# A change to a kernel

A Trainium2 kernel in raw Bass. Each change is traced through the code before it is run; then its result is given, and at the end why.

## The inputs

From the reference program:

~~~python
D_MODEL = 1024
BATCH = 1
SEQ = 1024
DEPTH = 2
ML_HEADS = 4
ML_DK = 64
ML_DV = 128
ML_CHUNK = 64
CONV_K = 4
GLA_HEADS = 4
GLA_DK = 64
GLA_DV = 128
GLA_CHUNK = 64
GLA_LOWRANK = 16
GLA_TAU = 16.0
ML_QK_W = ML_HEADS * ML_DK
ML_V_W = ML_HEADS * ML_DV
GLA_QK_W = GLA_HEADS * GLA_DK
GLA_V_W = GLA_HEADS * GLA_DV
AB_SPLITS = (2 * ML_QK_W, ML_V_W, ML_V_W, ML_HEADS, ML_HEADS, GLA_QK_W, GLA_QK_W, GLA_V_W, GLA_V_W, GLA_LOWRANK)
AB_IN = sum(AB_SPLITS)
AB_OUT = ML_V_W + GLA_V_W
SWA_Q_HEADS = 16
SWA_KV_HEADS = 2
SWA_HEAD_DIM = 64
SWA_GROUP = SWA_Q_HEADS // SWA_KV_HEADS
WINDOW = 128
ROT_DIM = SWA_HEAD_DIM // 4
ROPE_THETA = 500000.0
QKV_W = (SWA_Q_HEADS + 2 * SWA_KV_HEADS) * SWA_HEAD_DIM
N_GROUPS = 4
EXPERTS_PER_GROUP = 8
N_EXPERTS = N_GROUPS * EXPERTS_PER_GROUP
TOP_K = 2
D_FF_EXPERT = 512
MOE_BLOCK = 128
EPS = 1e-6
kernel_name = "hybrid_mlstm_gla_swa_hmoe"
F32 = jnp.float32
~~~

The reference program's inputs, by name, type and shape:

~~~text
x: float32 [1, 1024, 1024]
positions: int32 [1, 1024]
mix_norm: float32 [2, 1024]
ffn_norm: float32 [2, 1024]
final_norm: float32 [1024]
ab_w_in: float32 [1, 1024, 3096]
ab_conv_w: float32 [1, 4, 512]
ab_conv_b: float32 [1, 512]
ml_igate_b: float32 [1, 4]
ml_fgate_b: float32 [1, 4]
ml_head_norm: float32 [1, 512]
gla_w_lr_up: float32 [1, 16, 256]
gla_gate_b: float32 [1, 256]
gla_head_norm: float32 [1, 512]
ab_w_out: float32 [1, 1024, 1024]
swa_w_qkv: float32 [1, 1024, 1280]
swa_b_qkv: float32 [1, 1280]
swa_sinks: float32 [1, 16]
swa_w_o: float32 [1, 1024, 1024]
swa_b_o: float32 [1, 1024]
router_group_w: float32 [2, 1024, 4]
router_group_b: float32 [2, 4]
router_expert_w: float32 [2, 1024, 32]
router_expert_b: float32 [2, 32]
expert_w_gate: float32 [2, 32, 1024, 512]
expert_w_up: float32 [2, 32, 1024, 512]
expert_w_down: float32 [2, 32, 512, 1024]
~~~

## The kernel

This version passes the check below. Parts that the changes do not touch are left out, as marked.

~~~python
from contextlib import ExitStack
import concourse.bass as bass
from concourse import mybir
F32 = mybir.dt.float32
F32R = mybir.dt.float32r
I32 = mybir.dt.int32
U32 = mybir.dt.uint32
ALU = mybir.AluOpType
ACT = mybir.ActivationFunctionType
AX = mybir.AxisListType
ds = bass.ds
P = 128
BANK = 512
# ... lines 14 to 20 left out
Q_HEADS, KV_HEADS, HEAD_DIM, WINDOW = 16, 2, 64, 128
# ... lines 22 to 24 left out
N_EXPERTS = N_GROUPS * PER_GROUP
# ... lines 26 to 30 left out
class Memory:
# ... lines 32 to 41 left out
    def sb(self, name, shape, dtype=F32):
        return self.ctx.enter_context(self.nc.sbuf_tensor(f"{self.prefix}_{name}", shape, dtype))
    def ps(self, name, shape, dtype=F32):
        return self.ctx.enter_context(self.nc.psum_tensor(f"{self.prefix}_{name}", shape, dtype))
    def sem(self, name):
        self.sems.append(self.nc.alloc_semaphore(f"{self.prefix}_{name}"))
        return self.sems[-1]
# ... lines 49 to 67 left out
        self.both, self.before = (exact[:, at:at + 128].rearrange("p (t e) -> p t e", t=4) for at in (768, 896))
        self.made, self.masked, self.flags = y[:, 0:256], y[:, 256:288], y[:, 288:320]
# ... lines 70 to 97 left out
        last = v.tensor_scalar(R.before[:, 0], R.hot[:, 0, 0], 0.0, None, ALU.mult)
    else:
        last = v.tensor_tensor(R.before[:, t % 4], R.before[:, (t - 1) % 4].bitcast(F32), R.both[:, (t - 1) % 4].bitcast(F32), ALU.add)
# ... lines 101 to 121 left out
        last = v.tensor_scalar(R.slot_hot[:, k], c["iota"][:], R.slot[:, k:k + 1], None, ALU.is_equal)
# ... lines 123 to 125 left out
        last = mm(entered, R.slot_hot[:, k], R.block_hot[:, k].rearrange("p l n -> p (l n)"), start=(k == 0), stop=(k == 1))
# ... lines 127 to 148 left out
def split_tensor(mem, name, shape):
    return mem.sb(f"{name}_hi", shape, F32R), mem.sb(f"{name}_lo", shape, F32R)
class FirstExpert:
    def __init__(self, mem, layer):
        self.hi_ready = mem.sem(f"first{layer}_hi_ready")
        self.gathered = [mem.sem(f"first{layer}_gathered{j}") for j in range(2)]
# ... lines 155 to 163 left out
            mem.sb("pad", [P, 5 * 2048])
            self.x_rows = [mem.sb(f"x_rows{j}", [P, 1024]) for j in range(2)]
def experts(nc, keeper, c, A, layer, R, logits, weight, u_rows, y_rows, raw, raw_ready, over, after, ahead):
    E, UNITS, RAW, SPLIT = N_EXPERTS, 12, len(raw), 4
    last_pair = E // 2 - 1
    by_partition = lambda name: A[name][layer].rearrange("e (p a k) n -> e a p k n", p=P, a=2)
    w_gate, w_up = by_partition("expert_w_gate"), by_partition("expert_w_up")
    w_down = A["expert_w_down"][layer].rearrange("e (a k p) n -> e a p k n", p=P, a=2)
    with ExitStack() as ctx:
        mem = Memory(nc, ctx, f"exp{layer}", keeper)
# ... lines 174 to 176 left out
        x_hi, x_lo = split_tensor(mem, "x", [P, 8, P])
        split = [(ahead.w_hi[u] if u < 2 else hi, lo) for u, (hi, lo) in enumerate(split)]
        x_rows = ahead.x_rows
        weighted, tiles = layer == 1, 8 if layer == 1 else 1
# ... lines 181 to 183 left out
        (last_hi, last_lo), hot = split_tensor(mem, "last", [P, 1024]), mem.sb("hot", [P, 8, P], F32R)
# ... lines 185 to 190 left out
        gate_out, up_out = mem.ps("gate_out", [P, BANK]), mem.ps("up_out", [P, BANK])
        hid_turned, y_out = mem.ps("hid_turned", [P, 4, P]), mem.ps("y_out", [P, 1024])
        first_turned, first_hi, first_lo = (mem.sem(x) for x in ("first_turned", "first_hi", "first_lo"))
        zeroed, shifted, powered, diag_made, spread = (mem.sem(x) for x in ("zeroed", "shifted", "powered", "diag_made", "spread"))
        last_hi_made, last_made = mem.sem("last_hi_made"), mem.sem("last_made")
        gathered, scattered = ahead.gathered, [mem.sem(f"scattered{j}") for j in range(2)]
        lo_ready = [mem.sem(f"lo_ready{s}") for s in range(SPLIT)]
        unit_done, x_turned_s, x_hi_s, x_cols_s, silu_done, hid_ready, hid_turned_s, hid_hi_s, hid_cols_s, y_copied, y_free = (
            mem.sem(x) for x in ("unit_done", "x_turned", "x_hi", "x_cols", "silu_done", "hid_ready",
# ... lines 200 to 207 left out
        def sync(sp):
            def load(unit, src):
                s = raw_slot(unit)
                sp.wait_ge(lo_ready[split_slot((0, unit[1] - RAW))], lo_count((unit[0], unit[1] - RAW)))
                dst = raw[s][:].rearrange("p (k n) -> p k n", k=src.shape[1])
                sp.dma_start(dst, src).then_inc(raw_ready[s], 16)
            def gate_of(e, pair, u):
                for half in range(2):
                    load((pair, u + half), w_gate[e, half])
            def up_then_down(e, pair, u):
                for half in range(2):
                    load((pair, u + half), w_up[e, half])
                for half in range(2):
                    load((pair, u + 2 + half), w_down[e - 1, half])
            over.sync(sp)
            after.sync_early(sp)
            with sp.Fori(0, last_pair) as pair:
                for q in range(2):
# ... lines 226 to 232 stand in the diff
            pool.sem_inc(y_free, 1)
            def scatter(e):
                pool.wait_ge(y_copied, e + 2)
                pool.indirect_dma_start(y_rows, bass.IndirectOffsetOnAxis(ap=rows_y[:, e:e + 1], axis=0), y[e % 2][:], None,
                                        bounds_check=2047, oob_is_err=False).then_inc(scattered[e % 2], 16)
            def finish(e):
                pool.wait_ge(scattered[e % 2], 16 * (e // 2) + 16 + 16 * (e % 2))
                pool.sem_inc(y_free, 1)
            def gather(e):
                if e >= 2:
# ... lines 243 to 249 left out
            pool.indirect_dma_start(y_rows, bass.IndirectOffsetOnAxis(ap=rows_y[:, E - 1:E], axis=0), y[1][:], None,
# ... lines 251 to 253 left out
            for e in range(E - 1):
# ... lines 255 to 258 left out
                if e + 4 < E:
# ... lines 260 to 262 left out
            if not weighted:
                after.until_first_tile(pool)
                scatter(E - 1)
        def tensor(pe):
# ... lines 267 to 271 left out
                    last = nc.tensor.transpose(x_turned[:, k], x_rows[j][:, k * P:(k + 1) * P], c["ident"][:])
                last.then_inc(x_turned_s, 1)
            def multiply(unit, x_parts, k0, K, outs, first, last_unit):
                s = split_slot(unit)
                pe.wait_ge(lo_ready[s], lo_count(unit))
                w_hi, w_lo = (part[:].rearrange("p (k n) -> p k n", k=K) for part in split[s])
                hi, lo = x_parts
                for k in range(K):
                    for n, out in enumerate(outs):
                        cols = slice(n * BANK, (n + 1) * BANK)
                        for t, (x, w) in enumerate(((hi, w_hi), (hi, w_lo), (lo, w_hi))):
                            last = nc.tensor.matmul(out, x[:, k0 + k], w[:, k, cols], start=(first and k == 0 and t == 0),
                                                    stop=(last_unit and k == K - 1 and t == 2))
                last.then_inc(unit_done, 1)
            def gate_up(e, unit):
                pair, u = unit
                pe.wait_ge(x_cols_s, e + 1)
                pe.wait_ge(hid_ready, e + 1)
                for m, out in enumerate((gate_out, up_out)):
                    for half in range(2):
                        multiply((pair, u + 2 * m + half), (x_hi, x_lo), 4 * half, 4, [out[:]], half == 0, half == 1)
            def down_of(e, unit):
                pair, u = unit
                pe.wait_ge(hid_cols_s, e + 1)
                pe.wait_ge(y_copied, e + 1)
                for half in range(2):
                    multiply((pair, u + half), (hid_hi, hid_lo), 2 * half, 2, [y_out[:, 0:BANK], y_out[:, BANK:]], half == 0, half == 1)
            def turn_hid(e):
                pe.wait_ge(hid_ready, e + 2)
                for k in range(4):
                    last = nc.tensor.transpose(hid_turned[:, k], hid[:, k * P:(k + 1) * P], c["ident"][:])
                last.then_inc(hid_turned_s, 1)
            x_diag = [last_parts[:, half * BANK:(half + 1) * BANK] for half in range(2)]
            def spread_weights():
                pe.wait_ge(diag_made, 1)
# ... lines 307 to 312 left out
            for half in range(2):
                for k in range(4 * half, 4 * half + 4):
                    last = nc.tensor.transpose(x_turned[:, k], x_rows[0][:, k * P:(k + 1) * P], c["ident"][:])
                last.then_inc((first_turned, x_turned_s)[half], 1)
            pe.wait_ge(hid_ready, 1)
            for m, out in enumerate((gate_out, up_out)):
                for half in range(2):
                    if m == 0:
                        pe.wait_ge((first_lo, x_cols_s)[half], 1)
                    elif half == 1:
                        turn_x(1, 1, 0)
                    multiply((-1, 8 + 2 * m + half), (x_hi, x_lo), 4 * half, 4, [out[:]], half == 0, half == 1)
            turn_hid(0)
            if weighted:
                spread_weights()
            with pe.Fori(0, last_pair) as pair:
                for q in range(2):
                    e = 2 * pair + 1 + q
                    gate_up(e, (pair, 6 * q))
# ... lines 332 to 339 stand in the diff
            def make_hi(unit):
                act.wait_ge(raw_ready[raw_slot(unit)], loaded_count(unit))
                act.wait_ge(unit_done, number(unit) + 1)
                nc.scalar.activation(split[split_slot(unit)][0][:], raw[raw_slot(unit)][:], ACT.Copy).then_inc(hi_ready, 1)
            def x_high(e):
                act.wait_ge(x_turned_s, e + 1)
                nc.scalar.activation(x_hi[:], x_turned[:], ACT.Copy).then_inc(x_hi_s, 1)
            def silu_of(e, gate_unit):
                act.wait_ge(unit_done, done_count(gate_unit))
                act.wait_ge(hid_ready, e + 1)
                nc.scalar.activation(silu[:], gate_out[:], ACT.Silu).then_inc(silu_done, 1)
            def hid_high(e):
                act.wait_ge(hid_turned_s, e + 2)
                nc.scalar.activation(hid_hi[:], hid_turned[:], ACT.Copy).then_inc(hid_hi_s, 1)
            def copy_y(e, j, down_unit):
                act.wait_ge(unit_done, done_count(down_unit))
                act.wait_ge(y_free, e + 1)
                nc.scalar.activation(y[j][:], y_out[:], ACT.Copy).then_inc(y_copied, 1)
# ... lines 358 to 361 left out
            for half, (turned, done) in enumerate(((first_turned, first_hi), (x_turned_s, x_hi_s))):
                act.wait_ge(turned, 1)
                nc.scalar.activation(x_hi[:, 4 * half:4 * half + 4], x_turned[:, 4 * half:4 * half + 4], ACT.Copy).then_inc(done, 1)
            for u in range(10, 13):
                make_hi((-1, u))
# ... lines 367 to 369 left out
            make_hi((-1, 13))
            hid_high(0)
            make_hi((-1, 14))
            with act.Fori(0, last_pair) as pair:
                for q in range(2):
                    e, u = 2 * pair + 1 + q, 6 * q
                    make_hi((pair, u + 3))
                    make_hi((pair, u + 4))
                    silu_of(e, (pair, u + 1))
                    make_hi((pair, u + 5))
                    make_hi((pair, u + 6))
                    make_hi((pair, u + 7))
                    x_high(e + 1)
                    make_hi((pair, u + 8))
                    copy_y(e - 1, q, (pair, u + 5))
                    hid_high(e)
# ... lines 386 to 394 stand in the diff
            nc.scalar.activation(last_hi[:], y_out[:], ACT.Copy, scale=w_slot[:] if weighted else 1.0).then_inc(last_hi_made, 1)
            if not weighted:
                act.wait_ge(last_made, 1)
                copy_y(E - 1, 1, (last_pair, 7))
        def vector(dve):
            for s in range(SPLIT):
                dve.sem_inc(lo_ready[s], 1)
            dve.sem_inc(hid_ready, 1)
            def make_lo(unit):
                dve.wait_ge(hi_ready, number(unit) + 1)
                hi, lo = split[split_slot(unit)]
                nc.vector.tensor_tensor(lo[:], raw[raw_slot(unit)][:], hi[:].bitcast(F32), ALU.subtract).then_inc(lo_ready[split_slot(unit)], 1)
            def x_low(e):
                dve.wait_ge(x_hi_s, e + 1)
                nc.vector.tensor_tensor(x_lo[:], x_turned[:], x_hi[:].bitcast(F32), ALU.subtract).then_inc(x_cols_s, 1)
            def silu_times_up(e, up_unit):
                dve.wait_ge(unit_done, done_count(up_unit))
                dve.wait_ge(silu_done, e + 1)
                dve.wait_ge(hid_turned_s, e + 1)
                nc.vector.tensor_tensor(hid[:], silu[:], up_out[:], ALU.mult).then_inc(hid_ready, 1)
# ... lines 415 to 423 left out
            make_lo((-1, 8))
            make_lo((-1, 9))
            for half, (made, done) in enumerate(((first_hi, first_lo), (x_hi_s, x_cols_s))):
                part = slice(4 * half, 4 * half + 4)
                dve.wait_ge(made, 1)
                v.tensor_tensor(x_lo[:, part], x_turned[:, part], x_hi[:, part].bitcast(F32), ALU.subtract).then_inc(done, 1)
            v.memset(y[1][:], 0.0).then_inc(zeroed, 1)
            make_lo((-1, 10))
            make_lo((-1, 11))
# ... lines 433 to 439 left out
            v.tensor_copy(token[:], rows_u[:, E - 1:E])
            dve.drain()
            v.tensor_tensor(weight[:, 1], weight[:, 0], top[:, 1], ALU.mult)
            v.tensor_scalar(tokens[:], c["limits"][:, 0:8], -1.0, token[:], ALU.mult, ALU.add)
            dve.drain()
            v.tensor_tensor(late[:], weight[:], R.late[:], ALU.mult)
            dve.drain()
            v.tensor_tensor(w_last[:], late[:, 0], late[:, 1], ALU.add)
            if weighted:
                dve.drain()
                v.tensor_tensor(last_parts[:].rearrange("p (t n) -> p t n", t=8), bc(c["ident"][:], 1, 8), bc(w_last[:], 2, P), ALU.mult)\
                    .then_inc(diag_made, 1)
            make_lo((-1, 12))
            silu_times_up(0, (-1, 11))
            x_low(1)
            make_lo((-1, 13))
            hid_low(0)
            make_lo((-1, 14))
            if not weighted:
                dve.sem_inc(y_copied, 1)
            make_lo((0, 3))
            for t in range(tiles):
                v.tensor_scalar(hot[:, t], c["iota"][:], tokens[:, t:t + 1], None, ALU.is_equal)
            if weighted:
# ... lines 464 to 468 left out
            with dve.Fori(0, last_pair) as pair:
                for q in range(2):
                    e, u = 2 * pair + 1 + q, 6 * q
                    for ahead in range(4, 7):
                        make_lo((pair, u + ahead))
                    silu_times_up(e, (pair, u + 3))
                    x_low(e + 1)
                    make_lo((pair, u + 7))
                    make_lo((pair, u + 8))
                    hid_low(e)
# ... lines 479 to 486 stand in the diff
            if weighted:
                last = v.scalar_tensor_tensor(last_lo[:], y_out[:], w_slot[:], last_hi[:].bitcast(F32), ALU.mult, ALU.subtract)
            else:
                last = v.tensor_tensor(last_lo[:], y_out[:], last_hi[:].bitcast(F32), ALU.subtract)
            last.then_inc(last_made, 1)
        def until_last_rows(engine):
            engine.wait_ge(last_made, 1)
        def multiply_last(t, outs, first):
            for out, cols in zip(outs, (slice(0, BANK), slice(BANK, 1024))):
                for n, part in enumerate((last_hi, last_lo)):
                    last = nc.tensor.matmul(out, hot[:, t], part[:, cols], start=(first and n == 0), stop=(n == 1))
            return last
        def until_rows_stored(engine):
            engine.wait_ge(scattered[0], 16 * (E // 2))
            engine.wait_ge(scattered[1], 16 * (E // 2))
        def until_all_stored(engine):
            engine.wait_ge(scattered[1], 16 * (E // 2) + 16)
        def until_last_unit(engine, u):
            engine.wait_ge(unit_done, done_count((last_pair, u)))
        def until_slot_read(engine, s):
            u = {0: 2, 1: 3, 2: 4, 3: 5, 4: 6, 5: 7}[s]
            engine.wait_ge(lo_ready[split_slot((0, u))], lo_count((last_pair, u)))
    X = Stage()
    X.sync, X.gpsimd, X.tensor, X.scalar, X.vector = sync, gpsimd, tensor, scalar, vector
    X.w_last, X.multiply_last, X.until_last_rows, X.until_rows_stored, X.until_all_stored, X.until_last_unit, X.until_slot_read = (
        w_last, multiply_last, until_last_rows, until_rows_stored, until_all_stored, until_last_unit, until_slot_read)
    return X
def experts_over(nc, keeper, c, A, layer, R, u_rows, y_rows):
    w_gate = A["expert_w_gate"][layer].rearrange("e (p k) n -> e p k n", p=P)
    w_up = A["expert_w_up"][layer].rearrange("e (p k) n -> e p k n", p=P)
    w_down = A["expert_w_down"][layer].rearrange("e (k p) n -> e p k n", p=P)
    E = N_EXPERTS
    with ExitStack() as ctx:
        mem = Memory(nc, ctx, f"over{layer}", keeper)
# ... lines 521 to 524 left out
        mem.sb("pad", [P, 7 * BANK])
        gate, down = mem.sb("gate", [P, 8, BANK]), mem.sb("down", [P, 4, 1024])
        idx_u, idx_y = mem.sb("idx_u", [P, 1], I32), mem.sb("idx_y", [P, 1], I32)
        x_turned, gate_out, up_out = mem.ps("x_turned", [P, 8, P]), mem.ps("gate_out", [P, BANK]), mem.ps("up_out", [P, BANK])
        hid_turned, y_out = mem.ps("hid_turned", [P, 4, P]), mem.ps("y_out", [P, 1024])
        names = ("weights", "gathered", "x_turned_", "x_cols_", "multiplied", "silued", "hid_", "hid_turned_", "hid_cols_", "y_made", "y_copied", "scattered", "stored", "ended")
        s = {n: mem.sem(n) for n in names}
        def each_block(engine, body, first=None, last=None):
# ... lines 533 to 549 left out
        def gpsimd(pool):
            def clear():
                nc.gpsimd.memset(x_rows[:], 0.0)
                pool.sem_inc(s["stored"], 1)
# ... lines 554 to 556 left out
            def body(b, e):
# ... lines 558 to 567 left out
                pool.sem_inc(s["stored"], 1)
# ... lines 569 to 574 left out
                    last = nc.tensor.transpose(x_turned[:, k], x_rows[:, k * P:(k + 1) * P], c["ident"][:])
# ... lines 576 to 584 left out
                    last = nc.tensor.transpose(hid_turned[:, k], hid[:, k * P:(k + 1) * P], c["ident"][:])
# ... lines 586 to 593 left out
        def scalar(act):
            def body(b, e):
                act.wait_ge(s["multiplied"], b + 1)
                nc.scalar.activation(silu[:], gate_out[:], ACT.Silu).then_inc(s["silued"], 1)
                act.wait_ge(s["y_made"], b + 2)
                act.wait_ge(s["stored"], b + 1)
                nc.scalar.activation(y[:], y_out[:], ACT.Copy).then_inc(s["y_copied"], 1)
            each_block(act, body)
        def vector(dve):
            def body(b, e):
# ... lines 604 to 608 left out
                nc.vector.tensor_tensor(hid[:], silu[:], up_out[:], ALU.mult).then_inc(s["hid_"], 1)
# ... lines 610 to 615 left out
def load_first_units(sp, A, layer, raw, raw_ready, slots=range(6)):
    for m, (name, e) in enumerate((("expert_w_gate", 0), ("expert_w_up", 0), ("expert_w_gate", 1))):
        src = A[name][layer, e].rearrange("(p a k) n -> a p k n", p=P, a=2)
        for half in range(2):
# ... lines 620 to 715 left out
def layer0(nc, c, A, h, row_loads, const_loads, logits, router, gate_rows, u_rows, R, raw_ring, ring_ready, ahead):
    T, SLOTS, RAW, UNITS = 8, 3, 3, 9
    with ExitStack() as ctx:
        ahead.place(nc, 0, None)
        mem = Memory(nc, ctx, "l0")
# ... lines 721 to 730 left out
            first.sb("pad", [P, 8, 1024])
# ... lines 732 to 753 left out
        rows, junk = [gqk[:, j] for j in range(2)], gqk[:, 2]
# ... lines 755 to 757 left out
        grow, shrink, acc = h[:, 3:5], h[:, 5:7], h[:, 7]
# ... lines 759 to 772 left out
        root, scale, square = mem.sb("root", [P, T]), mem.sb("scale", [P, T]), c["causal_add"]
# ... lines 774 to 802 left out
        s = {n: mem.sem(n) for n in names}
        x_ready, raw_ready, w_ready, gates_ready, x_back, stored, gates_kept = ([mem.sem(f"{n}{j}") for j in range(k)] for n, k in (
# ... lines 805 to 815 left out
        with nc.Block() as block:
            @block.sync
            def _(sp):
# ... lines 819 to 845 left out
                def load_w(k):
                    sp.wait_ge(s["made"], 40 + 2 * (k // 2) + 2)
# ... lines 848 to 864 left out
                sp.dma_start(gain_row[:], broadcast_row(A["ffn_norm"][0], P)).then_inc(s["gain_ready"], 16)
                load_x_again(0)
                load_x_again(1)
                for t in range(T):
# ... lines 869 to 871 left out
                    sp.dma_start(u_rows[t * P:(t + 1) * P, :], slots[:, (t if t + 1 < T else T) % SLOTS]).then_inc(stored[t % SLOTS], 16)
                    if t + 2 < T:
                        load_x_again(t + 2)
                    if t + SLOTS < T:
                        sp.wait_ge(stored[t % SLOTS], 16 * (t // SLOTS + 1))
# ... lines 877 to 881 left out
                for j, n in enumerate((3, 3, 2)):
                    sp.wait_ge(stored[j], 16 * n)
                sp.wait_ge(s["consts_ready"], 16 * len(const_loads))
            @block.gpsimd
            def _(pool):
# ... lines 887 to 902 left out
                g.tensor_tensor(shifted[:].rearrange("p t h s -> p (t h) s"), bc(c["ident"][:], 1, 32),
                                bc(r[:].rearrange("p t h -> p (t h)"), 2, P), ALU.mult).then_inc(s["diag_made"], 1)
# ... lines 905 to 911 left out
                def end_keys(t):
# ... lines 913 to 915 left out
                    if t == 1:
                        pool.wait_ge(s["made"], 40)
# ... lines 918 to 933 left out
                pool.wait_ge(stored[0], 48)
# ... lines 935 to 937 left out
            def _(pe):
                mm = nc.tensor.matmul
# ... lines 940 to 945 left out
                        last = nc.tensor.transpose(x_turned[t % 2][:, k], rows[t % 2][:, k * P:(k + 1) * P], c["ident"][:])
# ... lines 947 to 956 left out
                def group_part(g, k):
# ... lines 958 to 975 left out
                    for j in range(2):
# ... lines 977 to 983 left out
                        if k == 7:
                            last.then_inc(s["made"], 1)
# ... lines 986 to 990 left out
                        last = nc.tensor.transpose(bank(5)[:, 8 * t:8 * t + 8], if_cols[:, span(t)], c["ident"][32:40, 32:40])
# ... lines 992 to 1000 left out
                def cumulate():
                    pe.wait_ge(s["logf_made"], 1)
                    mm(bank(5)[:, 0:32], c["tri"][:], logf[:].rearrange("p t h -> p (t h)"), start=True, stop=True).then_inc(s["cum_made"], 1)
                def spread_r(t):
                    pe.wait_ge(s["diag_made"], 1)
                    if t >= 2:
                        pe.wait_ge(s["spread_taken"], t - 1)
                    mm(bank(6 + t % 2), c["ones"][:], shifted[:, t], start=True, stop=True).then_inc(s["spread_made"], 1)
# ... lines 1009 to 1017 left out
                def carry(t):
                    pe.wait_ge(s["m_made"], t + 1)
                    pe.wait_ge(s["spread_taken"], T)
                    mm(bank(6)[:, 0:4], c["last_row"][:], carried[:, t], start=True, stop=True).then_inc(s["m_carried"], 1)
                def last_m():
                    pe.wait_ge(s["big_m_made"], 1)
                    mm(bank(7)[:, 0:32], c["last_row"][:], big_m[:].rearrange("p t h -> p (t h)"), start=True, stop=True).then_inc(s["last_made"], 1)
# ... lines 1025 to 1047 left out
                        nc.tensor.transpose(C_[:, a * P:(a + 1) * P], qk[:, 2 + a, span(t)], c["ident"][:])
                    for a in range(2):
                        last = nc.tensor.transpose(C_[:, 256 + a * P:256 + (a + 1) * P], k_end[t % 2][:, a], c["ident"][:])
# ... lines 1051 to 1055 left out
                        last = nc.tensor.transpose(C_[:, j * P:(j + 1) * P], prob[:, j * P:(j + 1) * P], c["ident"][:])
# ... lines 1057 to 1127 left out
                        last = nc.tensor.transpose(out_bank(u, half)[:, (k % 4) * P:(k % 4 + 1) * P], h[:, u, k * P:(k + 1) * P], c["ident"][:])
# ... lines 1129 to 1161 left out
                        last = nc.tensor.transpose(row_bank(u, half)[:, (k % 4) * P:(k % 4 + 1) * P], h[:, u, k * P:(k + 1) * P], c["ident"][:])
# ... lines 1163 to 1176 left out
                def rank(t):
                    pe.wait_ge(s["chosen"], t + 1)
                    rank_tokens(mm, c, R, logits, t, ranks_at(t)).then_inc(s["ranked"], 1)
                def enter(t):
                    pe.wait_ge(s["marked"], t + 1)
                    enter_tokens(mm, R, entered_at(t)).then_inc(s["entered"], 1)
                def count():
                    mm(counted, c["ones_exact"][:], R.both[:, (T - 1) % 4], start=True, stop=False)
                    mm(counted, c["ones_exact"][:], R.before[:, (T - 1) % 4], start=False, stop=True).then_inc(s["counted"], 1)
# ... lines 1186 to 1272 left out
                nc.tensor.transpose(bank(0)[:, 0:60], c["channel_rows"][:], c["ident"][0:60, 0:60]).then_inc(s["by_channel_turned"], 1)
# ... lines 1274 to 1313 left out
            def _(act):
# ... lines 1315 to 1318 left out
                def x_root(t):
# ... lines 1320 to 1322 left out
                    a.activation(root[:, t:t + 1], c["sums"][:, t:t + 1], ACT.Sqrt, bias=c["eps"][:], scale=1.0 / 1024).then_inc(s["rooted"], 1)
                def u_high(t):
                    act.wait_ge(s["turned_u"], t + 1)
                    a.activation(u_hi[:, t], x_turned[t % 2], ACT.Copy).then_inc(s["u_hi_made"], 1)
                def unit_high(i):
                    before = i - UNITS
# ... lines 1329 to 1331 left out
                    if before >= 0 and before % 8 == 7:
                        act.wait_ge(s["made"], before + 1)
                    elif before >= 0:
                        act.wait_ge(s["unit_done"], 7 * (before // 8) + before % 8 + 1)
                    a.activation(unit_hi[:, place(i)], raw[i % RAW][:], ACT.Copy, scale=c["mix_gain0"][:, i % 8:i % 8 + 1]).then_inc(s["unit_hi_made"], 1)
                def copy_small(half):
# ... lines 1338 to 1341 left out
                    a.activation(lowrank[0:LOWRANK, half * BANK:(half + 1) * BANK], x[0:LOWRANK], ACT.Copy).then_inc(s["small_copied"], 1)
# ... lines 1343 to 1545 left out
            def _(dve):
# ... lines 1547 to 1795 left out
                def normed_rows(u):
                    if u == 0:
                        dve.wait_ge(s["gain_ready"], 16)
# ... lines 1799 to 1802 left out
                last_rows = chunks(slots[:, T % SLOTS])
                def gain_last_rows():
                    dve.wait_ge(stored[T % SLOTS], 32)
# ... lines 1806 to 1916 left out
def layer1(nc, keeper, before, c, A, h, weight, y_rows, logits, router, u_rows, R, raw_ring, ring_ready, S, ahead):
    n_q, n_kv, half = Q_HEADS * HEAD_DIM, KV_HEADS * HEAD_DIM, ROT // 2
    n_qk, n_heads = n_q + n_kv, Q_HEADS + KV_HEADS
    GROUPS, PER, T = 4, 4, 8
# ... lines 1921 to 1923 left out
    with ExitStack() as ctx:
# ... lines 1925 to 1927 left out
            first.sb("before", [P, 5 * 2048])
            o_hi, o_lo = split_tensor(first, "o", [P, 8, P])
        mem = Memory(nc, ctx, "l1", keeper)
# ... lines 1931 to 1945 left out
        mem.sb("pad", [P, 256])
# ... lines 1947 to 1956 left out
        root, scale, neg_sinks = mem.sb("root", [P, T]), mem.sb("scale", [P, T]), mem.sb("neg_sinks", [P, Q_HEADS])
# ... lines 1958 to 1983 left out
        s = {n: mem.sem(n) for n in names}
        w_ready, y_ready, stored = ([mem.sem(f"{n}{j}") for j in range(k)] for n, k in (("w_ready", 4), ("y_ready", 3), ("stored", 3)))
# ... lines 1986 to 2007 left out
        def until_first_tile(pool):
            pool.wait_ge(y_ready[0], 16)
# ... lines 2010 to 2039 left out
        def sync(sp):
            def load_y(t):
# ... lines 2042 to 2045 left out
                elif t >= 3:
                    sp.wait_ge(s["combined"], t - 1)
                sp.dma_start(y[y_slot(t)], y_rows[256 * t:256 * t + 256, :].rearrange("(p k) d -> p k d", k=2)).then_inc(y_ready[y_slot(t)], 16)
# ... lines 2049 to 2068 left out
            sp.dma_start(row_a[:, 0:1024], broadcast_row(A["ffn_norm"][1], P)).then_inc(s["gain_ready"], 16)
            for t in range(T):
                sp.wait_ge(s["r_rows_made"], t + 1)
                sp.dma_start(u_rows[t * P:(t + 1) * P, :], r_rows[t]).then_inc(stored[t % 3], 16)
                if t == 4:
                    sp.wait_ge(s["o_turned"], 12)
                    for j, n in enumerate((2, 2, 1)):
                        sp.wait_ge(stored[j], 16 * n)
# ... lines 2077 to 2083 left out
            for j, n in enumerate((3, 3, 2)):
                sp.wait_ge(stored[j], 16 * n)
        def gpsimd(pool):
# ... lines 2087 to 2108 left out
            for t in range(T):
# ... lines 2110 to 2113 left out
                pool.wait_ge(s["rooted"], t + 1)
# ... lines 2115 to 2118 left out
            pool.wait_ge(stored[2], 32)
            g.memset(ahead.x_rows[0][:], 0.0)
            pool.wait_ge(stored[0], 48)
            g.memset(ahead.x_rows[1][:], 0.0)
            pool.drain()
        def tensor(pe):
            def turn_u(t):
                pe.wait_ge(s["combined"], t + 1)
# ... lines 2127 to 2129 left out
                    last = nc.tensor.transpose(turned[:, k], h[:, t, k * P:(k + 1) * P], c["ident"][:])
                last.then_inc(s["u_turned"], 1)
            def split_product(out_cols, hi, lo, w_done, part=range(8)):
                for k in part:
                    if w_done is not None:
                        pe.wait_ge(s["w_split"], w_done + k // 2)
                    for b in range(2):
                        cols = slice(b * BANK, (b + 1) * BANK)
# ... lines 2138 to 2140 left out
            def last_rows(t):
                before.until_last_rows(pe)
                before.multiply_last(t, [proj[0][:, 0:BANK], proj[0][:, BANK:]], True).then_inc(s["last_in"], 1)
# ... lines 2144 to 2173 left out
                    last = nc.tensor.transpose(turned[:, k], q[:, 0, k * P:(k + 1) * P], c["ident"][:])
                last.then_inc(s["q_turned"], 1)
            def turn_k(t, dst):
# ... lines 2177 to 2179 left out
                nc.tensor.transpose(dst, q[:, t, n_q:n_qk], c["ident"][:]).then_inc(s["k_turned"], 1)
# ... lines 2181 to 2208 left out
                        last = nc.tensor.transpose(turned[:, 2 * i + b if n else i], p_of[:, i, b], c["ident"][:])
# ... lines 2210 to 2242 left out
                    last = nc.tensor.transpose(Q_[:, (k % 4) * P:(k % 4 + 1) * P], q[:, u, k * P:(k + 1) * P], c["ident"][:])
                last.then_inc(s["o_turned"], 1)
            def project_out(u, b, first, end):
                cols = slice(b * BANK, (b + 1) * BANK)
# ... lines 2247 to 2267 left out
                    last = nc.tensor.transpose(Q_[:, (k % 4) * P:(k % 4 + 1) * P], h[:, u, k * P:(k + 1) * P], c["ident"][:])
# ... lines 2269 to 2284 left out
            def count():
                nc.tensor.matmul(counted, c["ones_exact"][:], R.both[:, (T - 1) % 4], start=True, stop=False)
                nc.tensor.matmul(counted, c["ones_exact"][:], R.before[:, (T - 1) % 4], start=False, stop=True).then_inc(s["counted"], 1)
# ... lines 2288 to 2367 left out
        def scalar(act):
            a = nc.scalar
            def root_of(t):
                act.wait_ge(s["combined"], t + 1)
                a.activation(squares, h[:, t], ACT.Square, accum_out=c["sums"][:, t:t + 1])
                act.drain()
                a.activation(root[:, t:t + 1], c["sums"][:, t:t + 1], ACT.Sqrt, bias=c["eps"][:], scale=1.0 / 1024).then_inc(s["rooted"], 1)
            def u_high(t):
# ... lines 2376 to 2378 left out
                a.activation(u_hi[t % 2], turned[:], ACT.Copy).then_inc(s["hi_made"], 1)
            def u_copy(t):
# ... lines 2381 to 2383 left out
                a.activation(u_cols, turned[:], ACT.Copy).then_inc(s["f_made"], 1)
            def w_o_high(k):
                act.wait_ge(w_ready[k // 2], 32)
                a.activation(w_hi[:, k], w_raw[:, k], ACT.Copy).then_inc(s["w_hi_made"], 1)
# ... lines 2388 to 2394 left out
            def copy_turned(G):
# ... lines 2396 to 2399 left out
                a.activation(prob_t[:, 0:n * P].rearrange("p (k q) -> p k q", k=n), turned[:, 0:n], ACT.Copy).then_inc(s["prob_copied"], 1)
            def out_high(u, half):
# ... lines 2402 to 2404 left out
                a.activation(o_hi[:, 4 * half:4 * half + 4], four(Q_), ACT.Copy).then_inc(s["o_hi_made"], 1)
            def h_root(u):
# ... lines 2407 to 2409 left out
                a.activation(root[:, u:u + 1], c["sums"][:, u:u + 1], ACT.Sqrt, bias=c["eps"][:], scale=1.0 / 1024).then_inc(s["h_rooted"], 1)
            def router_cols(u, half):
# ... lines 2412 to 2416 left out
                a.activation(r_cols[:, 4 * half:4 * half + 4], four(Q_), ACT.Copy).then_inc(s["r_cols_made"], 1)
# ... lines 2418 to 2431 left out
            a.activation(q_cols[0], turned[:], ACT.Copy).then_inc(s["q_copied"], 1)
# ... lines 2433 to 2458 left out
            for u in range(2):
                act.wait_ge(ring_ready[u], 16)
                a.activation(ahead.w_hi[u][:], raw_ring[u][:], ACT.Copy).then_inc(ahead.hi_ready, 1)
        def vector(dve):
# ... lines 2463 to 2470 left out
            def rows_in(t):
                j = y_slot(t)
                dve.wait_ge(y_ready[j], 16 * ((t - 1) // 2 + 1) if t else 16)
                v.scalar_tensor_tensor(h[:, t], y[j][:, 0], weight[:, 0, t:t + 1], h[:, t], ALU.mult, ALU.add)
                dve.drain()
                v.scalar_tensor_tensor(h[:, t], y[j][:, 1], weight[:, 1, t:t + 1], h[:, t], ALU.mult, ALU.add).then_inc(s["rows_in" if t == 0 else "combined"], 1)
            def last_in():
                dve.wait_ge(s["last_in"], 1)
                dve.drain()
                v.scalar_tensor_tensor(h[:, 0], proj[0], before.w_last[:, 0:1], h[:, 0], ALU.mult, ALU.add).then_inc(s["combined"], 1)
            def scale_of(t):
                dve.wait_ge(s["rooted"], t + 1)
# ... lines 2483 to 2490 left out
            def take_qkv(t):
# ... lines 2492 to 2494 left out
                v.scalar_tensor_tensor(q[:, t], wide[t % 2][:, 0:n_qk], scale[:, t:t + 1], row_a[:, 0:n_qk], ALU.mult, ALU.add).then_inc(s["taken"], 1)
# ... lines 2496 to 2551 left out
            def normed_rows(u):
                if u == 0:
                    dve.wait_ge(s["gain_ready"], 16)
# ... lines 2555 to 2634 left out
                    if g == 3 and 1 <= w < T - 1:
                        mark_places(v, dve, c, R, w - 1).then_inc(s["marked"], 1)
                    if G in W_O_AT:
                        w_o_low(W_O_AT.index(G))
            take_late_entries(T - 2)
            place_late(T - 1)
            dve.wait_ge(s["counted"], 1)
            take_levels(v, dve, c, R, counted)
            take_late_entries(T - 1)
            make_tables(v, dve, R)
# ... lines 2645 to 2662 stand in the diff
            before.until_last_unit(sp, 4)
            sp.dma_start(gain[:], broadcast_row(A["final_norm"], P)).then_inc(gain_ready, 16)
            before.until_rows_stored(sp)
            for t in range(T):
                if t < 6:
                    before.until_slot_read(sp, t)
                sp.dma_start(y[t][:], y_rows[256 * t:256 * t + 256, :].rearrange("(p k) d -> p k d", k=2)).then_inc(y_ready[t], 16)
            for t in range(T):
                sp.wait_ge(made, t + 1)
# ... lines 2672 to 2678 stand in the diff
                if t == 0:
                    pe.wait_ge(diag_made, 1)
# ... lines 2681 to 2720 stand in the diff
                if t == 0:
                    dve.wait_ge(gain_ready, 16)
                dve.wait_ge(rooted, t + 1)
# ... lines 2724 to 2735 stand in the diff
    S.sync, S.gpsimd, S.tensor, S.scalar, S.vector, S.sync_early, S.scalar_early, S.vector_early = sync, gpsimd, tensor, scalar, vector, sync_early, scalar_early, vector_early
def program(nc, A, out):
    u_rows = nc.dram_tensor("u_rows", (1024, 1024), F32, kind="Internal").ap()
    gate_rows = nc.dram_tensor("gate_rows", (1024, 1024), F32, kind="Internal").ap()
    y_rows = nc.dram_tensor("y_rows", (2048, 1024), F32, kind="Internal").ap()
    with ExitStack() as ctx:
        mem = Memory(nc, ctx, "base")
        h = mem.sb("h", [P, 8, 1024])
        logits, router, weight = mem.sb("logits", [P, 8, 36]), mem.sb("router", [P, 8, 36]), mem.sb("weight", [P, 2, 8])
        R = Routing(mem)
        c, row_loads, const_loads = make_constants(nc, mem, A)
        ahead = [FirstExpert(mem, layer) for layer in range(2)]
        ring_ready = [[mem.sem(f"ring{layer}_ready{j}") for j in range(6)] for layer in range(2)]
# ... lines 2749 to 2752 left out
        with ExitStack() as life:
            keeper, second = Memory(nc, life, "mid"), Stage()
            first = moe(nc, keeper, c, A, 0, R, logits, weight, u_rows, y_rows, raw, ring_ready[0], second, ahead[0])
            layer1(nc, keeper, first, c, A, h, weight, y_rows, logits, router, u_rows, R, raw, ring_ready[1], second, ahead[1])
            run_both(nc, first, second)
        with ExitStack() as life:
            keeper, second = Memory(nc, life, "end"), Stage()
            first = moe(nc, keeper, c, A, 1, R, logits, weight, u_rows, y_rows, raw, ring_ready[1], second, ahead[1])
            finish(nc, keeper, first, c, A, h, weight, y_rows, out, second)
# ... lines 2762 to 2780 left out
~~~

## The check

Each version is built for the chip and then run in the instruction-level simulator with its race detector on. The run must end, and the outputs must be finite and agree with the reference within bounds. A version can fail by a data race, a semaphore race, a deadlock, NaN or inf, wrong values, a read of memory that it has not written, or a refusal by the build. The simulator fills memory that was never written with NaN and refuses most reads of bytes that still belong to an earlier tile. The race detector takes semaphore waits and drains, with what follows from them, as order. Queue order serves between TensorE's matmuls and transposes, except in the row-tile case below; on another engine it does not order a compute instruction's write after an earlier compute instruction's read, whatever the distance. It also counts as data races, when nothing orders them, two engines on one PSUM bank and 32-partition quadrant, reads included; two matmuls from different row tiles of one tiling mode into one bank and quadrant; and two Pool instructions in which different Q7 cores both read or both write the same 16 partitions, the cores being counted from each operand's start partition. A wait on an engine's compute instruction covers its earlier compute instructions. Most reads of SBUF or PSUM bytes last written under another tensor's name are refused, padding included.

## Change 1, to the kernel above

~~~diff
--- before.py
+++ after.py
@@ -226,7 +226,13 @@
                     e = 2 * pair + 1 + q
                     up_then_down(e, pair, 6 * q + 2)
                     gate_of(e + 1, pair, 6 * q + 6)
-            up_then_down(E - 1, last_pair, 2)
+            if weighted:
+                for half in range(2):
+                    load((last_pair, 2 + half), w_down[E - 2, half])
+                for half in range(2):
+                    load((last_pair, 4 + half), w_up[E - 1, half])
+            else:
+                up_then_down(E - 1, last_pair, 2)
             for half in range(2):
                 load((last_pair, 6 + half), w_down[E - 1, half])
         def gpsimd(pool):
@@ -332,8 +338,17 @@
                     turn_x(e + 1, q, pair + 1)
                     down_of(e - 1, (pair, 6 * q + 4))
                     turn_hid(e)
-            gate_up(E - 1, (last_pair, 0))
-            down_of(E - 2, (last_pair, 4))
+            if weighted:
+                pe.wait_ge(x_cols_s, E)
+                pe.wait_ge(hid_ready, E)
+                for half in range(2):
+                    multiply((last_pair, half), (x_hi, x_lo), 4 * half, 4, [gate_out[:]], half == 0, half == 1)
+                down_of(E - 2, (last_pair, 2))
+                for half in range(2):
+                    multiply((last_pair, 4 + half), (x_hi, x_lo), 4 * half, 4, [up_out[:]], half == 0, half == 1)
+            else:
+                gate_up(E - 1, (last_pair, 0))
+                down_of(E - 2, (last_pair, 4))
             turn_hid(E - 1)
             down_of(E - 1, (last_pair, 6))
         def scalar(act):
@@ -386,9 +401,15 @@
             make_hi((last_pair, 3))
             make_hi((last_pair, 4))
             silu_of(E - 1, (last_pair, 1))
-            for u in range(5, 8):
-                make_hi((last_pair, u))
-            copy_y(E - 2, 0, (last_pair, 5))
+            if weighted:
+                make_hi((last_pair, 5))
+                make_hi((last_pair, 6))
+                copy_y(E - 2, 0, (last_pair, 3))
+                make_hi((last_pair, 7))
+            else:
+                for u in range(5, 8):
+                    make_hi((last_pair, u))
+                copy_y(E - 2, 0, (last_pair, 5))
             hid_high(E - 1)
             after.scalar_early(act)
             act.wait_ge(unit_done, done_count((last_pair, 7)))
@@ -479,8 +500,12 @@
                     make_lo((pair, u + 9))
             for u in range(4, 7):
                 make_lo((last_pair, u))
-            silu_times_up(E - 1, (last_pair, 3))
-            make_lo((last_pair, 7))
+            if weighted:
+                make_lo((last_pair, 7))
+                silu_times_up(E - 1, (last_pair, 5))
+            else:
+                silu_times_up(E - 1, (last_pair, 3))
+                make_lo((last_pair, 7))
             hid_low(E - 1)
             after.vector_early(dve)
             dve.wait_ge(last_hi_made, 1)
@@ -2645,18 +2670,18 @@
     S.sync, S.gpsimd, S.tensor, S.scalar, S.vector, S.sync_early, S.scalar_early, S.vector_early = sync, gpsimd, tensor, scalar, vector, sync_early, scalar_early, vector_early
     S.until_first_tile = until_first_tile
 def finish(nc, keeper, before, c, A, h, weight, y_rows, out, S):
-    T, ACC, both = 8, 4, (2, 4, 6)
+    T, ACC, EARLY = 8, 4, 2
     with ExitStack() as ctx:
         mem = Memory(nc, ctx, "finish", keeper)
         y = [mem.sb(f"y{j}", [P, 2, 1024]) for j in range(6)]
-        diag, gain, junk = mem.sb("diag", [P, T, 2, P]), mem.sb("gain", [P, 1024]), mem.sb("junk", [P, 1024])
+        diag, gain, junk = mem.sb("diag", [P, T, P]), mem.sb("gain", [P, 1024]), mem.sb("junk", [P, 1024])
         scale, root = mem.sb("scale", [P, T]), mem.sb("root", [P, T])
-        mem.sb("pad", [P, 3 * 4096 - 2 * T])
+        mem.sb("pad", [P, 3 * 4096 + T * P - 2 * T])
         y += [mem.sb(f"y{j}", [P, 2, 1024]) for j in range(6, T)]
         acc = [mem.ps(f"acc{j}", [P, 1024]) for j in range(ACC)]
         y_ready = [mem.sem(f"y_ready{j}") for j in range(T)]
-        diag_made, summed, combined, rooted, gain_ready, made, stored = (
-            mem.sem(x) for x in ("diag_made", "summed", "combined", "rooted", "gain_ready", "made", "stored"))
+        scaled, rows_added, diag_made, summed, combined, rooted, gain_ready, made, stored = (
+            mem.sem(x) for x in ("scaled", "rows_added", "diag_made", "summed", "combined", "rooted", "gain_ready", "made", "stored"))
         def sync_early(sp):
             pass
         def sync(sp):
@@ -2672,7 +2697,9 @@
                 sp.dma_start(out[0, t * P:(t + 1) * P, :], h[:, t]).then_inc(stored, 16)
             sp.wait_ge(stored, 16 * T)
         def gpsimd(pool):
-            before.until_last_rows(pool)
+            for t in range(EARLY, T - 1):
+                pool.wait_ge(scaled, t - EARLY + 1)
+                nc.gpsimd.tensor_tensor(h[:, t], h[:, t], y[t][:, 0], ALU.add).then_inc(rows_added, 1)
         def tensor(pe):
             mm = nc.tensor.matmul
             def rows(t):
@@ -2681,40 +2708,50 @@
                 if t >= ACC:
                     pe.wait_ge(combined, t - ACC + 1)
                 pe.wait_ge(y_ready[t], 16)
-                for k in (0, 1) if t in both else (1,):
-                    for b in range(2):
-                        cols = slice(b * BANK, (b + 1) * BANK)
-                        mm(acc[t % ACC][:, cols], diag[:, t, k], y[t][:, k, cols], start=(k == 0 or t not in both), stop=False)
+                for b in range(2):
+                    cols = slice(b * BANK, (b + 1) * BANK)
+                    mm(acc[t % ACC][:, cols], diag[:, t], y[t][:, 1, cols], start=True, stop=False)
             def last_rows(t):
                 if t == 0:
                     before.until_last_rows(pe)
                 before.multiply_last(t, [acc[t % ACC][:, 0:BANK], acc[t % ACC][:, BANK:]], False).then_inc(summed, 1)
-            for t in range(T):
-                rows(t)
-                last_rows(t)
+            for t in range(T + EARLY - 1):
+                if t < T:
+                    rows(t)
+                if t >= EARLY - 1:
+                    last_rows(t - EARLY + 1)
         def scalar_early(act):
             before.until_last_unit(act, 5)
             for t in range(T):
-                for k in (0, 1) if t in both else (1,):
-                    last = nc.scalar.activation(diag[:, t, k], c["ident"][:], ACT.Copy, scale=weight[:, k, t:t + 1])
+                last = nc.scalar.activation(diag[:, t], c["ident"][:], ACT.Copy, scale=weight[:, 1, t:t + 1])
             last.then_inc(diag_made, 1)
             nc.scalar.activation(root[:, 0:1], c["eps"][:], ACT.Sqrt)
             act.drain()
+        def add_rows(dve, t):
+            dve.wait_ge(y_ready[t], 16)
+            nc.vector.scalar_tensor_tensor(h[:, t], y[t][:, 0], weight[:, 0, t:t + 1], h[:, t], ALU.mult, ALU.add)
         def vector_early(dve):
-            pass
+            for t in range(EARLY):
+                add_rows(dve, t)
         def scalar(act):
+            def scale_rows(t):
+                act.wait_ge(y_ready[t], 16)
+                nc.scalar.activation(y[t][:, 0], y[t][:, 0], ACT.Copy, scale=weight[:, 0, t:t + 1]).then_inc(scaled, 1)
+            scale_rows(EARLY)
             for t in range(T):
+                if t + EARLY + 1 < T - 1:
+                    scale_rows(t + EARLY + 1)
                 act.wait_ge(combined, t + 1)
                 nc.scalar.activation(junk[:], h[:, t], ACT.Square, accum_out=c["sums"][:, t:t + 1])
                 act.drain()
                 nc.scalar.activation(root[:, t:t + 1], c["sums"][:, t:t + 1], ACT.Sqrt, bias=c["eps"][:], scale=1.0 / 1024).then_inc(rooted, 1)
         def vector(dve):
-            def rows(t):
-                if t not in both:
-                    dve.wait_ge(y_ready[t], 16)
-                    nc.vector.scalar_tensor_tensor(h[:, t], y[t][:, 0], weight[:, 0, t:t + 1], h[:, t], ALU.mult, ALU.add)
-                    dve.drain()
             def combine(t):
+                if EARLY <= t < T - 1:
+                    dve.wait_ge(rows_added, t - EARLY + 1)
+                if t == T - 1:
+                    add_rows(dve, t)
+                dve.drain()
                 dve.wait_ge(summed, t + 1)
                 nc.vector.tensor_tensor(h[:, t], h[:, t], acc[t % ACC][:], ALU.add).then_inc(combined, 1)
             def normed(t):
@@ -2724,12 +2761,8 @@
                 nc.vector.reciprocal(scale[:, t:t + 1], root[:, t:t + 1])
                 dve.drain()
                 nc.vector.scalar_tensor_tensor(h[:, t], h[:, t], scale[:, t:t + 1], gain[:], ALU.mult, ALU.mult).then_inc(made, 1)
-            rows(0)
-            rows(1)
             combine(0)
             for t in range(T):
-                if t + 2 < T:
-                    rows(t + 2)
                 if t + 1 < T:
                     combine(t + 1)
                 normed(t)
~~~

### Trace

1. Hunks, in order.
 - Sync: layer 1 tail loads become down E-2 in units 2 and 3, up E-1 in units 4 and 5.
 - Tensor: units 0,1 gate; 2,3 down E-2; 4,5 up E-1. Touches x_hi, x_lo, gate_out, up_out, y_out, unit_done.
 - Scalar: copy_y(E-2) follows unit 3 and precedes make_hi(7).
 - Vector: make_lo(7) precedes silu_times_up, which now uses unit 5.
 - finish allocation: diag halves to [P,8,128]; pad grows by T*P; semaphores scaled and rows_added appear.
 - finish gpsimd: adds for t=2..6. Tensor: one product per t, rows one ahead. Scalar: diag of weight 1 and scale_rows. Vector: add_rows(0), (1) early, add_rows(7) late.

2. Do loads and products agree? Units 2 and 3 hold `w_down[E - 2, half]`, viewed as K=2 by `down_of(E - 2, (last_pair, 2))`. Units 4 and 5 hold w_up with K=4 and go to up_out. E=32, so gate_up's old waits x_cols_s>=32 and hid_ready>=32 are repeated. They agree.

3. Can the tail hang? ACT makes hi 5 and 6, then copies y after unit 3, then makes hi 7. hi 7 needs the unit four before it, unit 3. Vector's lo 7 needs hi 7, and `silu_times_up(E - 1, (last_pair, 5))` needs PE unit 5, whose lo was issued earlier. y_free comes from Pool's earlier scatters. No cycle.

4. PSUM in the tail: ACT's silu reads gate_out after unit 1, while PE writes y_out and then up_out. Those are separate tensors of at least one bank each. Vector's read of up_out waits on unit 5. y_out is rewritten by down E-1 only after `pe.wait_ge(y_copied, e + 1)`, which is 32 for e=31, so E-2 is copied by then. Closed.

5. Early vector adds: add_rows(0) waits on y_ready[0] before last_hi_made. Its load waits for unit 4, rows stored and lo of unit 2. Rows stored needs scattered[0]>=256 and scattered[1]>=256. Even experts 0..30 give 16 scatters; the odd side has the initial zero scatter plus experts 1..29, also 16. E-1 is not scattered in layer 1. hid_low(E-1) and lo 7 precede the early adds on vector, so PE can finish down E-1. No hang.

6. finish layout in floats. y0..y5 take 6*2048=12288. Before: diag 2048 + gain 1024 + junk 1024 + 16 + pad 12288-16 = 16384. After: 1024+1024+1024+16+(12288+1024-16) = 16384. y6 and y7 keep their addresses, starting at 28672 past the start of y0.

7. What lay there in the experts? `until_slot_read` ties y0..y5 to raw slots 0..5 (6*2048=12288). Four split pairs take 4*2*2048=16384. So y6 begins where the splits end. The split line is left out, but x_hi and x_lo (1024 floats each) are allocated after it, with x_rows (2*1024) placed by FirstExpert after a pad of five 2048 blocks. Whether a gap for x_rows stands in the omitted lines decides y6 or y7; in both arrangements x_hi and x_lo fall under one of them.

8. What now orders the loads of y6 and y7 after the last read of x_hi and x_lo? Old order: gate and up were units 0..3, down E-2 was 4 and 5. `before.until_rows_stored(sp)` required E-2's scatter, hence copy_y after unit 5, hence every read of x_hi and x_lo.
 New order: copy_y waits `done_count(down_unit)` with unit 3. Units 4 and 5 read x_hi and x_lo later. Unit 5 reads `x[:, k0 + k]` for k0=4, k=0..3.

9. Other sync waits are taken in turn. `before.until_last_unit(sp, 4)` covers unit 4 and not unit 5. Rows stored covers unit 3. The slot waits cover lo of units 2..7. Does lo 7 imply unit 5? make_lo(7) needs hi_ready from make_hi(7), which waits `unit_done >= number(unit) + 1`. The first units of the kernel must pass that wait before any product, so the counter starts at SPLIT=4 and the wait names unit 3.
 Vector formerly ran silu_times_up before make_lo(7), and now runs it after, so the wait for unit 5 cannot reach lo 7. For t=6 and t=7 the loop has no slot wait at all: `if t < 6`. ACT's `until_last_unit(act, 5)` posts nothing that sync awaits before the loads. Completion of y0..y5 is not awaited by sync and would not imply unit 5 either.
 The DMA write into x_hi/x_lo bytes and TensorE's read in unit 5 are left unordered. The Trainium skill's "DMA: Bandwidth & Descriptors" page says the completion semaphore is the ordering a kernel author has; here no semaphore joins the two sides.

10. Remaining places. diag, gain, junk, scale and root now sit inside split 0 (3088 of 4096 floats), read last by unit 4. gain's DMA waits for unit 4 and ACT for unit 5. Fine.
 Pool's operands are SBUF; `scaled` is raised for t=2, then 3..6, five times, and Pool waits 1..5. combine waits rows_added 1..5. combine(7) does add_rows, then a drain. The early adds are drained in combine too.
 rows(1) now precedes the last-rows wait on PE: acc1 is banks 2 and 3 of finish. With x_turned first, gate_out and up_out are there, both read before down E-1 could start; y_out lies further on. The line placing x_turned is left out. rows(4) waits combined>=1 after last_rows(0), so no hang. Accumulation starts with `start=True` per bank, followed by last_rows with False, so the sums hold.

11. Weighing: arithmetic, waits for progress and spaces hold. The one fault found is the lost cover of unit 5's reads of x_hi/x_lo against the y6/y7 loads, which a race detector working from semaphore order would meet regardless of timing. The remaining doubt is the omitted placement lines. A data race is the forecast.

Verdict before the run: it fails with a data race (chance of passing: 17 in 100).

### Result

The version failed with a data race.

~~~text
RaceCondition: Single-core race (core 0)
WRITE(finish_y7) without proper synchronization with prior op READ(exp1_x_hi) which is PE instruction #9470, but this WRITE is only synchronized with PE instructions through #9468. The current op is SDMA packets on HWDGE queue of SP (qSPDynamicHW) engines 0,1,2,3,4,5,6,7,8,9,10,11,12,13,14,15 (#544 on engine 0).
Prior Instruction I-12041 :  PE Matmult out=[dt.float32@exp1_up_out_set:[[512, 128], [1, 512]]] in=[dt.float32r@exp1_w1_lo_set:[[2048, 128], [1, 512]], dt.float32r@exp1_x_hi_set+512:[[1024, 128], [1, 128]]] start_tensor_calc=False stop_tensor_calc=False tile_size=(128, 128) tile_position=(0, 0) 
Current Instruction I-11160 :  SP DMACopy out=[dt.float32@finish_y7_set:[[2048, 128], [1, 2048]]] in=[dt.float32@y_rows_set+1835008:[[2048, 128], [1, 2048]]] queue=qSPDynamicHW mode=Copy oob_is_err=True cce_op=AluOpType.bypass single_packet=False ant_dge_precooked=True  update:S[finish_y_ready7]+=16
~~~

## Trying a fix

Steps 8 and 9 found this fault: PE #9470 is unit 5's `(hi, w_lo)` product at k=0 (`exp1_x_hi_set+512`), while SP's write of `finish_y7` is ordered only through #9468, the end of unit 4. Sync needs a wait for unit 5.

~~~diff
--- before.py
+++ after.py
@@ -2692,4 +2692,6 @@
                 if t < 6:
                     before.until_slot_read(sp, t)
+                elif t == 6:
+                    before.until_last_unit(sp, 5)
                 sp.dma_start(y[t][:], y_rows[256 * t:256 * t + 256, :].rearrange("(p k) d -> p k d", k=2)).then_inc(y_ready[t], 16)
             for t in range(T):
~~~

The wait stands before the load of y6, and queue order puts the load of y7 behind it, so both follow unit 5 and all earlier reads of `x_hi` and `x_lo`. Every expert load is issued before it, so unit 5 needs nothing later from sync and no cycle forms. The early loads and the new unit order stay. The remaining risk is a second race in the new Pool or ACT work in `finish`, or in lines left out. Chance of passing: 86 in 100.

The patched version passed the check.

The pass confirms that waiting for unit 5 removes the race; the patched version was not run on a chip. The wait cures the fault by real order and keeps the reordered tail. It gives up overlap of the y6 load with unit 5. Only y7 is named in the message; whether y6 needs the wait rests on left-out placement lines. No run tested the Pool adds or `scale_rows` alone.

## Why change 1 failed

The deciding rule is the check's: semaphore waits and drains, with what follows from them, order a DMA write after another engine's read. Before the change, gate and up were units 0 to 3, so the reads were covered by SP's wait for unit 4, and by the copy of E-2 after unit 5 and through it the scatter. After the change neither reaches unit 5. The Trainium skill's "DMA: Bandwidth & Descriptors" page says waits happen on the issuing sequencer, and no wait that SP makes before the load of y7 reaches unit 5, so a chip has no order here either and could overwrite `x_hi` before unit 5 has read it; this was not run.

The trace in hindsight. The forecast of a data race was right, and by the real cause. Steps 8 and 9 decided it and hold. The message settles step 7's doubt in favour of y7 for `x_hi`; whether y6 overlaps anything still read is not shown.

The float totals recount: 16384 before and after, y6 at 28672, and 16 scatters on each side, which is a semaphore count of 256.

Step 7's layout, step 9's numbering of `make_hi` waits, and step 10's claims on split 0 and bank positions rest on left-out lines. Step 10 did not weigh `ahead.w_hi[u] if u < 2 else hi`, which takes two of the hi tensors from `FirstExpert`, whose placement of them is left out. The patched version's pass shows no second fault there.

To carry over. When a change reorders products so that a read moves behind a completion that others wait on, list every later reader of buffers whose bytes a following stage reloads, and check that each reload's waits still reach the last of those reads.
